# A change to a kernel

A Trainium2 kernel in raw Bass. Each change is traced through the code before it is run; then its result is given, and at the end why.

## The inputs

From the reference program:

~~~python
D_MODEL = 1024
BATCH = 1
SEQ = 512
DEPTH = 2
MLA_HEADS = 6
MLA_Q_RANK = 384
MLA_KV_RANK = 256
MLA_NOPE = 64
MLA_ROPE = 32
MLA_QK = MLA_NOPE + MLA_ROPE
MLA_V = 64
DIFF_HEADS = 4
DIFF_QK = 64
DIFF_V = 2 * DIFF_QK
GQA_HEADS = 6
GQA_KV_HEADS = 2
GQA_GROUP = GQA_HEADS // GQA_KV_HEADS
GQA_DIM = 64
GRID_W = 64
Q_BLOCK = 128
ROPE_THETA = 10000.0
EPS = 1e-6
FFN_HIDDEN = -(-(8 * D_MODEL) // (3 * 256)) * 256
IN_SIZES = [
    MLA_Q_RANK, MLA_KV_RANK, MLA_ROPE,
    DIFF_HEADS * 2 * DIFF_QK, DIFF_HEADS * 2 * DIFF_QK, DIFF_HEADS * DIFF_V,
    GQA_HEADS * GQA_DIM, GQA_KV_HEADS * GQA_DIM, GQA_KV_HEADS * GQA_DIM,
]
IN_WIDTH = sum(IN_SIZES)
IN_OFFSETS = [int(v) for v in np.cumsum(IN_SIZES)[:-1]]
MIX_WIDTH = MLA_HEADS * MLA_V + DIFF_HEADS * DIFF_V + GQA_HEADS * GQA_DIM
DEPTH_2 = 1
CTX_LEN = 256
CHUNK = 64
GLA_HEADS = 4
GLA_DK = D_MODEL // 2
GLA_DV = D_MODEL
GLA_DK_HEAD = GLA_DK // GLA_HEADS
GLA_DV_HEAD = GLA_DV // GLA_HEADS
GLA_RANK = 16
def setup_inputs(seed=0):
    out = dict(first_inputs(seed))
    for name, value in second_inputs(seed + 1).items():
        if name != "x":
            out[name + "_2"] = value
    return out
def setup_inputs(seed=0):
    import zlib
    import numpy as np
    out = dict(_drawn_inputs(seed))
    spreads = {}
    factors = {'mla_q_norm': 8.0,
     'mla_kv_norm': 5.486,
     'mla_q_gain': 8.0,
     'mla_k_gain': 8.0,
     'gqa_q_gain': 8.0,
     'gqa_k_gain': 8.0,
     'mlstm_conv_w_2': 7.554,
     'mlstm_conv_b_2': 8.0,
     'mlstm_norm_g_2': 3.428}
    for name, (base, spread) in spreads.items():
        noise = np.random.default_rng([zlib.crc32(name.encode()), seed]).standard_normal(out[name].shape)
        drawn = base * np.exp(spread * noise) if base else spread * noise
        out[name] = jnp.asarray(drawn.astype(out[name].dtype))
    for name, factor in factors.items():
        out[name] = (out[name] * factor).astype(out[name].dtype)
    return out
~~~

## The kernel

This version passes the check below. Parts that the changes do not touch are left out, as marked.

~~~python
import numpy as np
from itertools import chain
from contextlib import ExitStack
import concourse.bass as bass
from concourse import mybir
F32 = mybir.dt.float32
ALU = mybir.AluOpType
ACT = mybir.ActivationFunctionType
AX = mybir.AxisListType
D, S, L, P = 1024, 512, 2, 128
KT, TT = D // P, S // P
EPS = 1e-6
AH, AR, AC, AN, AQK, AV = 6, 384, 256, 64, 96, 64
RD = AQK - AN
BH, BD, BV = 4, 64, 128
GH, GK, GD = 6, 2, 64
# ... lines 17 to 19 left out
FT = FF // P
CT = 256 // P
NH2, DK, DV = 4, 128, 256
CH = 64
SEQ2 = 256 + S
NC2 = SEQ2 // CH
RANK = 16
O_GLA = (0, 512, 1024, 2048)
O_LR = 3072
O_ML = (3104, 3616, 4128, 5152)
O_GATES = 6176
O_BR = 6192
class Program:
    def __init__(self, engine, chain=None):
        self.e, self.chain, self.seen = engine, chain, {}
    def more(self, sem, k=1):
        self.seen[sem] = self.seen.get(sem, 0) + k
        self.e.wait_ge(sem, self.seen[sem])
    def do(self, ins, sem=None):
        sem = sem or self.chain
        ins.then_inc(sem, 1)
        self.more(sem)
    def also(self, sem):
        self.e.sem_inc(sem, 1)
    def release(self, sem):
        self.also(sem)
        self.seen[sem] = self.seen.get(sem, 0) + 1
class Banks:
    def __init__(self, banks, filled, emptied):
        self.banks, self.filled, self.emptied, self.n = banks, filled, emptied, 0
    def fill(self, engine):
        if self.n >= len(self.banks):
            engine.wait_ge(self.emptied, self.n - len(self.banks) + 1)
        self.n += 1
        return self.banks[(self.n - 1) % len(self.banks)]
    def take(self, engine):
        self.n += 1
        engine.wait_ge(self.filled, self.n)
        return self.banks[(self.n - 1) % len(self.banks)]
def build(nc, A, out):
    ctx = ExitStack()
    with ctx:
        def sb(name, shape, dt=F32):
            return ctx.enter_context(nc.sbuf_tensor(name, shape, dt))
# ... lines 64 to 70 stand in the diff
        eps = sb("eps", [P, 1])
        ropeA = C[:, 0:256].rearrange("p (a b c) -> p a b c", a=4, b=2)
# ... lines 73 to 89 left out
        mod = sb("mod", [P, 48, 2])
        gm = sb("gm", [P, 3, KT])
        dec = sb("dec", [P, 2, NC2])
        ssg = sb("ssg", [P, TT])
        rsg = sb("rsg", [P, TT])
# ... lines 95 to 111 left out
        NSLOT, SLOT = 3, 4096
        with ExitStack() as mixing:
# ... lines 114 to 128 stand in the diff
        xL0 = sb("xL0", [P, KT // 2, S], FR)
        hH = sb("hH", [P, FT, S], FR)
        hL = sb("hL", [P, FT, S], FR)
        xL1 = sb("xL1", [P, KT // 2, S], FR)
        kept = sb("kept", [P, 2048])
        FP = 2 * KT * P
# ... lines 135 to 140 stand in the diff
        vtmp = R[:, 10752:11904].rearrange("p (a c) -> p a c", a=2)
        ptmp = R[:, 11904:12288].rearrange("p (a c) -> p a c", a=2)
# ... lines 143 to 151 left out
        Pb = R[:, 24576:25600].rearrange("p (a c) -> p a c", a=2)
        PTb = R[:, 25600:26624].rearrange("p (a c) -> p a c", a=2)
# ... lines 154 to 158 left out
        def x_high(k):
            return UP[:, k, 256:768]
# ... lines 161 to 170 left out
        N_DIFF, N_PAIR = BH * TT, (BH + GH // 2 + AH // 2) * TT
        FAMILY = ["diff"] * N_DIFF + ["gqa"] * (GH // 2 * TT) + ["mla"] * (AH // 2 * TT)
# ... lines 173 to 176 left out
        ITEMS = [item for p_ in sorted(BESIDE) for item in BESIDE[p_]]
# ... lines 178 to 196 left out
        VA, VB, VG = 0, AH * AV, AH * AV + BH * BV
        Y = R[:, 0:4096].rearrange("p (a c) -> p a c", a=KT)
        YM = R[:, 4096:8192].rearrange("p (a c) -> p a c", a=KT)
# ... lines 200 to 253 left out
        rB = [ring_rows for ring_rows in (R[0:NH2, m_rows:m_rows + 768],
                                          R[0:NH2, m_rows + 768:m_rows + 1536])]
# ... lines 256 to 264 stand in the diff
        A_BANKS_2 = A_BANKS + [SP[0][:, 0, :]]
# ... lines 266 to 276 left out
        ADA = [(m, 0) for m in range(16)] + [(m, 1) for m in range(16)] + [(m, 0) for m in range(16, 48)]
# ... lines 278 to 281 left out
        w_in = [sem(f"w_in{i}") for i in range(NSLOT)]
        read_by = []
        a_full, a_free = sem("a_full"), sem("a_free")
# ... lines 285 to 290 stand in the diff
        gate_full, gate_scaled = sem("gate_full"), sem("gate_scaled")
        wo_in = sem("wo_in")
        root_ready = sem("root_ready")
        xn_ready = sem("xn_ready")
        x_ready = sem("x_ready")
# ... lines 296 to 314 left out
        ada_summed, ada_full, ada_read = sem("ada_summed"), sem("ada_full"), sem("ada_read")
        wh_ready, wl_ready, half_read = sem("wh_ready"), sem("wl_ready"), sem("half_read")
# ... lines 317 to 321 left out
        vec_in, tab_in, ctx_in = sem("vec_in"), sem("tab_in"), sem("ctx_in")
        cs_ready, mod_ready = sem("cs_ready"), sem("mod_ready")
        ctx_ready = sem("ctx_ready")
# ... lines 325 to 328 left out
        og_ready, og_root, og_normed, y_ready = sem("og_ready"), sem("og_root"), sem("og_normed"), sem("y_ready")
# ... lines 330 to 334 left out
        gate_ready, gate_used, br_ready = sem("gate_ready"), sem("gate_used"), sem("br_ready")
        def slot(i, k, c, off=0):
            return ring[:, i, off:off + k * c].rearrange("p (k c) -> p k c", k=k)
        def cols(w, a, b):
            return w.rearrange("(k p) c -> p k c", p=P)[:, :, a:b]
# ... lines 340 to 343 left out
        NF = FT + 2 * KT
# ... lines 345 to 347 left out
        before = []
# ... lines 349 to 356 left out
        W_IN = (quarter_pieces("diff_qk", c1, 2 * BH * BV)
# ... lines 358 to 361 left out
        def piece_parts(i, n):
            h = SLOT // 2
            return [ring_parts[:, i, o:o + KT * n].rearrange("p (k c) -> p k c", k=KT) for o in (h, 0)]
# ... lines 365 to 372 left out
        def layer_pieces(l):
            w = A["w_in"][l]
            for _, a, n in W_IN:
                yield lambda i, a=a, n=n: [(slot(i, KT, n), cols(w, a, a + n))]
# ... lines 377 to 380 left out
        def piece_landed(l, j):
# ... lines 382 to 385 left out
            return j % NSLOT, 16 * n
# ... lines 387 to 415 stand in the diff
            u = ap.unsqueeze(at)
# ... lines 417 to 458 left out
            return list(range(6)) if d == 0 else [1, 0] + list(range(5, 1, -1))
# ... lines 460 to 471 stand in the diff
                for half in range(2):
# ... lines 473 to 477 left out
        def _(pool):
            pg = Program(pool, pool_step)
            n = 0
            def small(dst, src):
                nonlocal n
                pool.dma_start(dst, src, allow_slow_non_contiguous=True).then_inc(const_in, 16)
                n += 1
# ... lines 485 to 590 left out
            pool.dma_start(tribias, A["c_tribias"]).then_inc(tab_in, 16)
            pool.dma_start(tri, A["c_tri"]).then_inc(tab_in, 16)
            pool.dma_start(pick, A["c_pick"]).then_inc(tab_in, 16)
# ... lines 594 to 606 stand in the diff
            fold_squares()
        @block.tensor
        def _(pe):
            pp = Program(pe)
            ab, db = Banks(A_BANKS, a_full, a_free), Banks(DB_RING, d_full, d_free)
            piece = 0
            got = [0] * NSLOT
            def weights(dmas=1):
                nonlocal piece
                i = piece % NSLOT
                got[i] += 16 * dmas
                pe.wait_ge(w_in[i], got[i])
                piece += 1
                return i
            def mm(o, a, b, first, last):
                return nc.tensor.matmul(o, a, b, start=first, stop=last)
# ... lines 623 to 626 left out
            def run(steps):
                for _ in steps:
                    pass
            def transposes(views, rows_):
# ... lines 631 to 633 left out
                ins.then_inc(a_full, 1)
            pe.wait_ge(x_in[0], 32)
            for k in range(KT):
                if k == KT // 2:
# ... lines 638 to 654 stand in the diff
                        pp.more(folded, KT - 2)
# ... lines 656 to 661 left out
            def folded_sums(total, last):
                two_sums(ab.fill(pe), total, last).then_inc(a_full, 1)
# ... lines 664 to 667 left out
            def spread_roots(n):
                bank = db.fill(pe)
                pp.more(diag_ready)
                mm(bank[:, 0:n], ones[:, :], dg[:, 0:n], True, True).then_inc(d_full, 1)
# ... lines 672 to 712 left out
                def beside(p_):
                    for item in BESIDE.get(p_, ()):
                        n = ITEMS.index(item)
                        if item == "gk":
                            pe.wait_ge(gT_ready, (l + 1) * TT)
                        if item == "mq0":
                            pe.wait_ge(aT_ready, (l + 1) * TT)
                        bank = id(ITEM_BANK[n])
                        part_transposes(l, item, released[bank])
                        released[bank] = (qk_ready, done + n + 1)
# ... lines 723 to 886 left out
            def ffn(l):
# ... lines 888 to 951 left out
                if l < L:
                    pe.wait_ge(ada_read, (l + 1) * N_ADA)
            for l in range(L):
                layer(l)
# ... lines 956 to 967 stand in the diff
                    for t in range(CT):
# ... lines 969 to 1015 stand in the diff
                    next(steps, None)
            def no_projections(name, m=0):
# ... lines 1018 to 1027 left out
            def gla_scan(h, d, nxt):
                _, _, v_, _ = head(h)
# ... lines 1030 to 1040 left out
                for c in order:
                    b_, t = c % 2 * CH, c // 2
# ... lines 1043 to 1049 left out
                for j in range(TT):
# ... lines 1051 to 1056 left out
                    ins.then_inc(d_full, 1)
            def head_outputs():
                pp.more(og_normed)
                for m in range(2):
                    bank = db.fill(pe)
# ... lines 1062 to 1073 stand in the diff
                decay_inputs(h, 1)
                if h + 1 < NH2:
# ... lines 1076 to 1080 left out
                run(nxt("v", 1))
                gla_scan(h, 0, nxt)
# ... lines 1083 to 1093 stand in the diff
            for g in range(4):
                job(ab, lambda b: b[0:NH2, 0:256], [(ident[0:16, 4 * g:4 * g + 4], G16[:, 0:256])])
# ... lines 1096 to 1102 stand in the diff
            pp.more(rows_exp, 2)
            bank = db.fill(pe)
# ... lines 1105 to 1108 left out
            ins.then_inc(d_full, 1)
            def mlstm_scan(h, d, nxt):
                q_, k_, v_, _ = head(h)
# ... lines 1112 to 1136 left out
                pe.wait_ge(a_free, transposed)
# ... lines 1138 to 1141 left out
                pp.more(sc_ready)
                pp.more(st_ready)
# ... lines 1144 to 1159 stand in the diff
                run(nxt("v", 0))
                mlstm_scan(h, 0, nxt)
                mlstm_scan(h, 1, nxt)
# ... lines 1163 to 1187 stand in the diff
            for t in range(TT):
                for half in range(2):
# ... lines 1190 to 1192 left out
                    ins.then_inc(a_full, 1)
        @block.sync
        def _(sp):
            sp.dma_start(ident[:, :], A["c_ident"][:, :]).then_inc(x_in[0], 16)
            for a in range(2):
                half = slice(a * D // 2, (a + 1) * D // 2)
                sp.dma_start(xin[:, :, half], A["x"][0].rearrange("(t p) c -> p t c", p=P)[:, :, half]).then_inc(x_in[a], 16)
            base = 0
            def load(j, piece):
                i = j % NSLOT
                if j >= NSLOT:
                    sp.wait_ge(*read_by[base + j - NSLOT])
                for dst, src in piece(i):
# ... lines 1206 to 1212 stand in the diff
                        sp.wait_ge(first_wl_ready, 1)
                    elif q >= 2:
                        sp.wait_ge(wl_ready, g - 1 - l // L)
                    r = raws[:, g % 2, :]
                    if q < FT:
                        for a in range(2):
                            sp.dma_start(r[:, a * KT * P:(a + 1) * KT * P].rearrange("p (k c) -> p k c", k=KT),
                                         cols(up_down[0], a * FF + q * P, a * FF + (q + 1) * P)).then_inc(raw_in[g % 2], 16)
# ... lines 1221 to 1224 left out
                    if ada_at(l, q) is not None:
# ... lines 1226 to 1228 left out
                        sp.dma_start(ada_half(a).rearrange("p (k c) -> p k c", k=KT),
                                     cols(A["w_ada_2"][0], ADA[a][0] * P, (ADA[a][0] + 1) * P)).then_inc(ada_in[a % 2], 16)
            for l in range(L):
                for j, piece in enumerate(layer_pieces(l)):
                    if l > 0 and j == 0:
                        sp.wait_ge(wl_ready, l * NF - 1)
                    if l > 0 and j == 1:
                        sp.wait_ge(*f_by[l * NF - 1])
                    load(j, piece)
                sp.wait_ge(ot_full, (l + 1) * (N_PAIR - N_DIFF) // TT)
                for dst, src in wo_piece(l, *WO[-1])(None):
# ... lines 1240 to 1248 stand in the diff
        def _(act):
            ap = Program(act, act_step)
# ... lines 1251 to 1263 left out
            def high_tile(dst, k):
                ap.more(scaled)
                ap.do(f(dst, Pb[:, k % 2, :], ACT.Copy), high_ready)
# ... lines 1267 to 1293 left out
            def root(nt=TT):
                bank = ab.take(act)
                ap.do(f(rt[:, 0:nt], bank[:, 0:nt], ACT.Sqrt, bias=eps[:, :], scale=1.0 / D), a_free)
                ap.also(root_ready)
# ... lines 1298 to 1464 left out
            def ffn_silu(l):
                for q in range(NF):
# ... lines 1467 to 1488 left out
                    if l + 1 < L and q == NF - 2:
                        act.wait_ge(wl_ready, (l + 1) * NF)
# ... lines 1491 to 1496 left out
                layer(l)
# ... lines 1498 to 1511 stand in the diff
                q_, k_, v_, g_ = head(h)
                mlstm = h >= NH2
                for name, m in jobs:
                    if h >= 2:
                        act.wait_ge(y_ready, h - 1)
                    bank = ab.take(act)
                    if name == "v":
                        copy_out(v_[:, m, 0:DV], bank[:, 0:DV], a_free)
                    elif name == "gate":
                        ap.do(f(g_[:, m, :], bank[:, :], ACT.Sigmoid if mlstm else ACT.Silu), a_free)
                        if m == 1 and not mlstm:
                            ap.also(head_in)
                    elif mlstm:
                        a_, n = (1, 512) if name == "q" else ((515, 256), (773, 512))[m]
                        copy_out(raw[:, a_:a_ + n], bank[:, 0:n], a_free)
                        if name == "k" and m == 1:
                            ap.also(raw_ready)
                    elif name == "q":
                        ap.do(f(q_, bank[:, :], ACT.Copy, scale=float(DK) ** -0.5), a_free)
                    else:
                        a_, n = ((0, 256), (256, 512))[m]
                        copy_out(k_[:, a_:a_ + n], bank[:, 0:n], a_free)
            def decay_exponents(h, d, beside=()):
# ... lines 1535 to 1545 left out
                last = W3.rearrange("p (c l) -> p c l", l=CH)[:, :, CH - 1 if d == 0 else 0]
# ... lines 1547 to 1554 left out
            def head_norm(scratch):
                ap.more(og_ready)
# ... lines 1557 to 1563 stand in the diff
                decay_exponents(h, 1, [("k", 0)] if n_ < NH2 else ())
                if n_ < NH2:
# ... lines 1566 to 1603 left out
                def beside(*jobs):
                    if h + 1 < NH2:
                        evacuate(NH2 + h + 1, *jobs)
# ... lines 1607 to 1634 left out
        def _(dve):
# ... lines 1636 to 1650 left out
            def set_lambda():
                dve.wait_ge(lam_exp, 1)
                for l in range(L):
                    vp.do(v.tensor_tensor(lams[:, l, 0:1], lams[:, l, 3:4], lams[:, l, 2:3], ALU.subtract))
# ... lines 1655 to 1665 stand in the diff
                for k in range(KT):
                    vp.do(v.scalar_tensor_tensor(dst[:, k, :], src[:, k, :], gain(k), inv, ALU.mult, ALU.mult),
                          xn_ready if shift is None else None)
                    if shift is not None:
                        vp.do(v.tensor_scalar(dst[:, k, :], dst[:, k, :], shift(k), None, ALU.add), xn_ready)
                vp.release(d_free)
# ... lines 1672 to 1680 left out
            def low(l, item):
# ... lines 1682 to 1828 left out
            inv = PTb[:, 0, :]
            def scaled_products(l):
                for j in range(FT):
# ... lines 1832 to 1838 left out
                    vp.also(silu_used)
                    split_low(l, j + 2)
# ... lines 1841 to 1849 stand in the diff
                for k in range(KT):
                    t = Pb[:, k % 2, :]
                    vp.do(v.scalar_tensor_tensor(t, xT[:, k, :], gain(k), inv, ALU.mult, ALU.mult),
                          scaled if shift is None else None)
                    if shift is not None:
                        vp.do(v.tensor_scalar(t, t, shift(k), None, ALU.add), scaled)
                    if k >= 1:
                        low(k - 1)
                low(KT - 1)
                vp.release(d_free)
# ... lines 1860 to 1863 left out
            def split(high, low, value, sem):
                vp.do(v.tensor_copy(high, value))
                vp.do(v.tensor_tensor(low, value, high.bitcast(F32), ALU.subtract), sem)
# ... lines 1867 to 1897 left out
            sh1, sc1, g1, sh2, sc2, g2 = range(0, 48, KT)
            dve.wait_ge(vec_in, 16 * N_VEC)
            dve.wait_ge(ada_read, len(ADA))
# ... lines 1901 to 1909 stand in the diff
            vp.do(v.memset(seg[:, 0:SEQ2:CH], 0.0))
            def decays(h, d):
                q_, k_, _, _ = head(h)
# ... lines 1913 to 1921 left out
                last = b[:, :, CH - 1 if d == 0 else 0]
# ... lines 1923 to 2058 left out
            for h in range(NH2):
# ... lines 2060 to 2063 left out
                head_outputs(h, 4, YM)
            for m in range(KT):
# ... lines 2066 to 2074 stand in the diff
                vp.do(v.scalar_tensor_tensor(xm, bank[:, :].rearrange("p (c r) -> p r c", r=8), mod[:, g1 + m, 0:1], xm,
                                             ALU.mult, ALU.add), d_free)
# ... lines 2077 to 2082 left out
def constants():
    f = np.float32
    def cs(pos, dim):
        inv = (f(1) / np.power(f(10000.0), np.arange(0, dim, 2, dtype=f) / f(dim))).astype(f)
# ... lines 2087 to 2100 left out
    bias = np.stack([np.where(fwd, 0, -1e30), np.where(bwd, 0, -1e30)], 1).astype(f)
# ... lines 2102 to 2127 left out
~~~

## The check

Each version is built for the chip and then run in the instruction-level simulator with its race detector on. The run must end, and the outputs must be finite and agree with the reference within bounds. A version can fail by a data race, a semaphore race, a deadlock, NaN or inf, wrong values, a read of memory that it has not written, or a refusal by the build. The simulator fills memory that was never written with NaN and refuses most reads of bytes that still belong to an earlier tile. The race detector takes semaphore waits and drains, with what follows from them, as order. Queue order serves between TensorE's matmuls and transposes, except in the row-tile case below; on another engine it does not order a compute instruction's write after an earlier compute instruction's read, whatever the distance. It also counts as data races, when nothing orders them, two engines on one PSUM bank and 32-partition quadrant, reads included; two matmuls from different row tiles of one tiling mode into one bank and quadrant; and two Pool instructions in which different Q7 cores both read or both write the same 16 partitions, the cores being counted from each operand's start partition. A wait on an engine's compute instruction covers its earlier compute instructions. Most reads of SBUF or PSUM bytes last written under another tensor's name are refused, padding included.

## Change 1, to the kernel above

~~~diff
--- before.py
+++ after.py
@@ -64,7 +64,6 @@
         def sem(name):
             return ctx.enter_context(nc.semaphore(name))
         xT = sb("xT", [P, KT, S])
-        spare = sb("spare", [P, 2, KT * P])
         C = sb("C", [P, 2944])
         ident = sb("ident", [P, P])
         ones = sb("ones", [P, P])
@@ -114,15 +113,20 @@
             U = mixing.enter_context(nc.sbuf_tensor("U", [P, KT, 768], F32))
             R = mixing.enter_context(nc.sbuf_tensor("R", [P, 26624], F32))
             ring = mixing.enter_context(nc.sbuf_tensor("ring", [P, NSLOT, SLOT], F32))
+            spare = mixing.enter_context(nc.sbuf_tensor("spare", [P, 2, KT * P], F32))
         with ExitStack() as parts:
             UP = parts.enter_context(nc.sbuf_tensor("U_parts", [P, KT, 768], mybir.dt.float32r))
             QK_AT = 14208
             parts.enter_context(nc.sbuf_tensor("R_beside", [P, 26624], F32))
             ring_parts = parts.enter_context(nc.sbuf_tensor("ring_parts", [P, NSLOT, SLOT], mybir.dt.float32r))
+            spare_parts = parts.enter_context(nc.sbuf_tensor("spare_parts", [P, KT, 256], mybir.dt.float32r))
         with ExitStack() as stacked:
             stacked.enter_context(nc.sbuf_tensor("U_under", [P, KT, 768], F32))
             stacked.enter_context(nc.sbuf_tensor("R_under", [P, QK_AT], F32))
             QKP = stacked.enter_context(nc.sbuf_tensor("QK_parts", [P, 20, S], mybir.dt.float32r))
+        with ExitStack() as late:
+            late.enter_context(nc.sbuf_tensor("U_late", [P, KT, 768], F32))
+            R_parts = late.enter_context(nc.sbuf_tensor("R_parts", [P, 26624], mybir.dt.float32r))
         xn = U[:, :, 256:768]
         FR = mybir.dt.float32r
         xH = sb("xH", [P, KT, S], FR)
@@ -135,6 +139,7 @@
         raws = sb("raws", [P, 2, FP])
         wH = sb("wH", [P, 2, FP], FR)
         wL = sb("wL", [P, 2, FP], FR)
+        sb("spare_held", [P, 2, KT * P])
         T = R[:, 0:4608].rearrange("p (t c) -> p t c", t=TT)
         Tg = R[:, 4608:6656].rearrange("p (t c) -> p t c", t=TT)
         V = R[:, 6656:10752].rearrange("p (t c) -> p t c", t=TT)
@@ -256,9 +261,17 @@
         rM = [R[0:NH2, m_rows + 1536:m_rows + 2304],
               R[0:NH2, m_rows + 2304:m_rows + 3072]]
         rT = R[0:NH2, at:at + 768]
-        ctxin = R[:, 14208:16256].rearrange("p (t c) -> p t c", t=CT)
-        ctxT = R[:, 16256:18304].rearrange("p (k c) -> p k c", k=KT)
-        U0 = U[:, :, 0:256]
+        ctxin = spare
+        ctxT = R[:, 18304:20352].rearrange("p (k c) -> p k c", k=KT)
+        LR_AT, GATES_AT = 15884, 26136
+        BR_HIGH, BR_LOW = [R_parts[:, a:a + KT * S].rearrange("p (k c) -> p k c", k=KT) for a in (8192, 12288)]
+        LATE_AT = 16384
+        def u_low(k):
+            return ring_parts[:, 2, k * S:(k + 1) * S]
+        def ctx_high_part(k):
+            return UP[:, k, 0:256]
+        def ctx_low_part(k):
+            return spare_parts[:, k, :]
         psum = [ctx.enter_context(nc.psum_tensor(f"ps{i}", [P, 512], F32)) for i in range(4)]
         SP = [ctx.enter_context(nc.psum_tensor(f"scores{i}", [P, 2, 512], F32)) for i in range(2)]
         A_BANKS, D_BANKS = psum[0:2], psum[2:4]
@@ -285,6 +298,11 @@
         d_full, d_free = sem("d_full"), sem("d_free")
         act_step, dve_step, pool_step = sem("act_step"), sem("dve_step"), sem("pool_step")
         setup = sem("setup")
+        piece_in = [sem(f"piece_in{i}") for i in range(4)]
+        br_in = [sem("br_in0"), sem("br_in1")]
+        lr_in, gates_in = sem("lr_in"), sem("gates_in")
+        piece_split, lr_split, gates_split = sem("piece_split"), sem("lr_split"), sem("gates_split")
+        ctx_root, ctx_inverse, ctx_split = sem("ctx_root"), sem("ctx_inverse"), sem("ctx_split")
         sq_ready, folded = sem("sq_ready"), sem("folded")
         sums_full, spread_full, inv_copied = sem("sums_full"), sem("spread_full"), sem("inv_copied")
         token_inv_ready, lat_eps_ready = sem("token_inv_ready"), sem("lat_eps_ready")
@@ -387,29 +405,37 @@
         def ada_at(l, q):
             a = l * N_ADA + q - ADA_FIRST
             return a if l < L and 0 <= q - ADA_FIRST < N_ADA else None
-        def second_pieces():
-            w = A["w_in_2"][0]
-            yield lambda i: [(slot(i, KT, 32), cols(w, O_LR, O_LR + 32))]
-            for o in (O_GLA, O_ML):
-                for h in range(NH2):
-                    if o is O_ML and h == 1:
-                        yield lambda i: [(slot(i, KT, 16), cols(w, O_GATES, O_GATES + 16))]
-                    gate = lambda i, h=h, o=o: [(slot(i, KT, DV), cols(w, o[3] + h * DV, o[3] + (h + 1) * DV))]
-                    if o is O_ML and h == 0:
-                        yield gate
-                    yield lambda i, h=h, o=o: [
-                        (slot(i, KT, DK, 0), cols(w, o[0] + h * DK, o[0] + (h + 1) * DK)),
-                        (slot(i, KT, DK, KT * DK), cols(w, o[1] + h * DK, o[1] + (h + 1) * DK)),
-                        (slot(i, KT, DV, 2 * KT * DK), cols(w, o[2] + h * DV, o[2] + (h + 1) * DV))]
-                    if o is O_GLA or h > 0:
-                        yield gate
-            for m in range(KT):
-                yield lambda i, m=m: [
-                    (slot(i, KT, P, n * KT * P), cols(src, a + m * P, a + (m + 1) * P))
-                    for n, (src, a) in enumerate(((w, O_BR), (A["w_br_gla_2"][0], 0), (w, O_BR + D), (A["w_br_mlstm_2"][0], 0)))]
-            for j in range(2):
-                yield lambda i, j=j: [(slot(i, KT, 512), cols(A["w_out_2"][0], j * 512, (j + 1) * 512))]
-        PROJECTIONS = [("q", 0), ("k", 0), ("k", 1)] + [("v", t) for t in range(6)] + [("gate", 0), ("gate", 1)]
+        SECOND = ([(name, h) for h in range(NH2) for name in ("qk", "v", "gate")]
+                  + [("v", NH2), ("gate", NH2), ("qk", NH2)]
+                  + [(name, h) for h in range(NH2 + 1, 2 * NH2) for name in ("qk", "v", "gate")])
+        N_PROJ = len(SECOND)
+        SECOND += [("branch", m) for m in range(KT)] + [("out", j) for j in range(4)]
+        PLACE = [j % 2 for j in range(N_PROJ)] + [(0, 2, 3)[j % 3] for j in range(KT + 4)]
+        def place_parts(i, raw_at=None, n=256):
+            if i < 2:
+                return slot(i, KT, n), *piece_parts(i, n)
+            at_ = LATE_AT + (i - 2) * SLOT
+            a, b = [slice(o, o + KT * n) for o in (at_, at_ + SLOT // 2)]
+            return [t.rearrange("p (k c) -> p k c", k=KT) for t in (R[:, a], R_parts[:, b], R_parts[:, a])]
+        def small_parts(at_, n):
+            a, b = slice(at_, at_ + KT * n), slice(at_ + KT * n, at_ + 2 * KT * n)
+            return [t.rearrange("p (k c) -> p k c", k=KT) for t in (R[:, a], R_parts[:, b], R_parts[:, a])]
+        def second_dmas(j):
+            (name, h), w = SECOND[j], A["w_in_2"][0]
+            dst = place_parts(PLACE[j])[0]
+            if name == "branch":
+                return [(dst[:, :, n * P:(n + 1) * P], cols(w, O_BR + n * D + h * P, O_BR + n * D + (h + 1) * P)) for n in range(2)]
+            if name == "out":
+                return [(dst, cols(A["w_out_2"][0], h * 256, (h + 1) * 256))]
+            o, h = (O_GLA, O_ML)[h // NH2], h % NH2
+            if name == "qk":
+                return [(dst[:, :, n * DK:(n + 1) * DK], cols(w, o[n] + h * DK, o[n] + (h + 1) * DK)) for n in range(2)]
+            n = 2 if name == "v" else 3
+            return [(dst, cols(w, o[n] + h * DV, o[n] + (h + 1) * DV))]
+        read_second, branch_read = [None] * len(SECOND), []
+        def branch_raw(m, n):
+            return slot(1, KT, P, m % 2 * (SLOT // 2) + n * KT * P)
+        PROJECTIONS = [("q", 0), ("k", 1), ("k", 0)] + [("v", t) for t in range(6)] + [("gate", 0), ("gate", 1)]
         N_CONST = 4 + L * (6 + 1 + 4)
         N_VEC = 1 + 5 + 3 + 1 + 2 + 1
         def bc(ap, n, at):
@@ -460,12 +486,11 @@
         ptile = R[:, g_at + 3840:g_at + 4352]
         assert g_at + 4352 <= 26496
         gla_squares, mlstm_squares = R[:, g_at + 3584:g_at + 3840], kdm[:, 0:DV]
-        vtmp2 = R[:, 12288:12800].rearrange("p (a c) -> p a c", a=1)
-        BR = R[:, 8192:8192 + 4096].rearrange("p (k c) -> p k c", k=KT)
         POOL_TILES = 4
         def permute(pg, e, k, scratch):
-            pg.do(e.tensor_copy(scratch.rearrange("p (c r) -> p c r", r=8), xn[:, k, :].rearrange("p (r c) -> p c r", c=64)))
-            pg.do(e.tensor_copy(xn[:, k, :], scratch))
+            for part in (x_high(k), u_low(k)):
+                pg.do(e.tensor_copy(scratch.rearrange("p (c r) -> p c r", r=8), part.bitcast(F32).rearrange("p (r c) -> p c r", c=64)))
+                pg.do(e.tensor_copy(part, scratch))
         def finish_act(act, ap, ab, f):
             ysb = R[:, 14208:14208 + TT * D].rearrange("p (t c) -> p t c", t=TT)
             for t in range(TT):
@@ -594,13 +619,34 @@
             pg.do(nc.gpsimd.memset(wup, 0.0))
             for d in range(2):
                 pool.dma_start(wup[d * RANK:(d + 1) * RANK, d, :], A["gla_w_up_2"][0, d]).then_inc(tab_in, 16)
-            pg.more(x_ready, KT)
-            pool.dma_start(ctxin, A["ctx_2"][0].rearrange("(t p) c -> p t c", p=P)).then_inc(ctx_in, 16)
+            landed = [0] * 4
+            def split_piece(j):
+                i = PLACE[j]
+                landed[i] += 16 * len(second_dmas(j))
+                pool.wait_ge(piece_in[i], landed[i])
+                raw_, high, low = place_parts(i)
+                pg.do(nc.gpsimd.tensor_copy(high, raw_))
+                pg.do(nc.gpsimd.tensor_tensor(low, raw_, high.bitcast(F32), ALU.subtract), piece_split)
+            def split_small(came, at_, n_, done):
+                pool.wait_ge(came, 16)
+                raw_, high, low = small_parts(at_, n_)
+                pg.do(nc.gpsimd.tensor_copy(high, raw_))
+                pg.do(nc.gpsimd.tensor_tensor(low, raw_, high.bitcast(F32), ALU.subtract), done)
+            pool.wait_ge(wl_ready, L * NF)
+            split_piece(0)
+            split_small(lr_in, LR_AT, 2 * RANK, lr_split)
+            for j in range(1, 4):
+                split_piece(j)
+            split_small(gates_in, GATES_AT, 16, gates_split)
+            for j in range(4, SECOND.index(("gate", NH2))):
+                split_piece(j)
             pool.wait_ge(head_in, NH2)
             for k in range(POOL_TILES):
                 permute(pg, nc.gpsimd, k, ptile)
             pg.also(u_permuted)
-            pg.seen[sq_ready] = (2 * L + 1) * KT
+            for j in range(SECOND.index(("gate", NH2)), len(SECOND)):
+                split_piece(j)
+            pg.seen[sq_ready] = 2 * L * KT
             pg.seen[folded] = 2 * L * (KT - 2)
             fold_squares()
             first_low(L)
@@ -638,17 +684,6 @@
                     pe.wait_ge(x_in[1], 16)
                 transposes([xin[:, t, k * P:(k + 1) * P] for t in range(TT)], P)
             pe.wait_ge(setup, 2)
-            def norm_sums(src, nt, ks, bank=None):
-                if bank is None:
-                    bank = ab.fill(pe)
-                for k in ks:
-                    pp.more(sq_ready)
-                    for t in range(nt):
-                        ins = nc.tensor.matmul(bank[:, t:t + 1], src(k)[:, t * P:(t + 1) * P], ones[:, 0:1],
-                                               start=k == 0 and t == 0, stop=k == KT - 1, skip_group_check=True)
-                    if k == KT - 1:
-                        ins.then_inc(a_full, 1)
-                return bank
             def two_sums(bank, total, last):
                 for n, square in enumerate((total, last)):
                     if n == 0:
@@ -956,12 +991,32 @@
             pe.wait_ge(a_free, ab.n)
             ab.banks = A_BANKS_2
             piece = 0
-            Xc = lambda k: U0[:, k, :]
+            XP = lambda k: (x_high(k), u_low(k))
+            XcP = lambda k: (ctx_high_part(k), ctx_low_part(k))
             def job(ring_, o, pairs):
                 bank = ring_.fill(pe)
                 group(ring_, o(bank), pairs).then_inc(ring_.filled, 1)
+            def parts_steps(o, a, b, on_tile=None):
+                for k in range(KT):
+                    if on_tile:
+                        on_tile()
+                    (ah, al), (bh, bl) = a(k), b(k)
+                    mm(o, ah, bh, k == 0, False)
+                    mm(o, ah, bl, False, False)
+                    yield mm(o, al, bh, False, k == KT - 1)
+            def parts_job(ring_, o, a, b, on_tile=None):
+                bank = ring_.fill(pe)
+                for ins in parts_steps(o(bank), a, b, on_tile):
+                    pass
+                ins.then_inc(ring_.filled, 1)
+            def small(at_, n):
+                _, high, low = small_parts(at_, n)
+                return lambda k: (high[:, k, :], low[:, k, :])
+            def piece_columns(j, a, n):
+                _, high, low = place_parts(PLACE[j])
+                return lambda k: (high[:, k, a:a + n], low[:, k, a:a + n])
             spread_roots(S)
-            pe.wait_ge(ctx_in, 16)
+            pp.more(ctx_ready, CT)
             for kp in range(4):
                 bank = ab.fill(pe)
                 for k in range(2):
@@ -969,47 +1024,25 @@
                         ins = nc.tensor.transpose(bank[:, k * 256 + t * P:k * 256 + (t + 1) * P],
                                                   ctxin[:, t, (2 * kp + k) * P:(2 * kp + k + 1) * P], ident[:, :])
                 ins.then_inc(a_full, 1)
-            norm_sums(Xc, CT, range(KT))
-            spread_roots(256)
-            pp.more(xn_ready, KT)
-            i = weights()
-            w = slot(i, KT, 32)
-            job(ab, lambda b: b[0:32, :], [(w[:, k, :], X(k)) for k in range(KT)])
-            pp.more(xn_ready, KT)
-            job(ab, lambda b: b[0:32, 0:256], [(w[:, k, :], Xc(k)) for k in range(KT)])
-            read_by.append((a_full, ab.n))
-            pe.wait_ge(tab_in, 80)
-            def projections(gates_first=False):
-                at_slot, entry = [None, None], [None, None]
-                def piece_of(part):
-                    if at_slot[part] is None:
-                        at_slot[part], entry[part] = weights((3, 1)[part]), len(read_by)
-                        read_by.append(None)
+            pe.wait_ge(lr_split, 1)
+            parts_job(ab, lambda b: b[0:32, :], small(LR_AT, 2 * RANK), XP, lambda: pp.more(xn_ready))
+            def projections(h):
                 def steps(name, m=0):
-                    part = 1 if name == "gate" else 0
-                    if gates_first:
-                        piece_of(1)
-                    piece_of(part)
-                    i = at_slot[part]
+                    j = SECOND.index(("qk" if name in "qk" else name, h))
+                    pe.wait_ge(piece_split, j + 1)
                     bank = ab.fill(pe)
-                    if name == "q":
-                        o, pairs = bank[:, :], [(slot(i, KT, DK)[:, k, :], X(k)) for k in range(KT)]
-                    elif name == "k":
-                        w = slot(i, KT, DK, KT * DK)
-                        o = bank[:, 0:256] if m == 0 else bank[:, :]
-                        pairs = [(w[:, k, :], (Xc, X)[m](k)) for k in range(KT)]
-                    elif name == "v":
-                        w = slot(i, KT, DV, 2 * KT * DK)
-                        f_, t = (Xc, m) if m < CT else (X, m - CT)
-                        o, pairs = bank[:, 0:DV], [(f_(k)[:, t * P:(t + 1) * P], w[:, k, :]) for k in range(KT)]
+                    if name == "v":
+                        f_, t = (XcP, m) if m < CT else (XP, m - CT)
+                        o, a, b = bank[:, 0:DV], lambda k: [x[:, t * P:(t + 1) * P] for x in f_(k)], piece_columns(j, 0, DV)
                     else:
-                        o, pairs = bank[:, :], [(slot(i, KT, DV)[:, k, m * P:(m + 1) * P], X(k)) for k in range(KT)]
-                    for k, (a_, b_) in enumerate(pairs):
-                        ins = mm(o, a_, b_, k == 0, k == KT - 1)
-                        if k == KT - 1:
-                            ins.then_inc(a_full, 1)
-                            read_by[entry[part]] = (a_full, ab.n)
+                        of_context = name == "k" and m == 0
+                        o, b = bank[:, 0:256] if of_context else bank[:, :], XcP if of_context else XP
+                        a = piece_columns(j, DK if name == "k" else m * P, P)
+                    for ins in parts_steps(o, a, b):
+                        done = ins
                         yield
+                    done.then_inc(a_full, 1)
+                    read_second[j] = (a_full, ab.n)
                 return steps
             def some(steps, n):
                 for _ in range(n):
@@ -1062,12 +1095,17 @@
                     for t in range(TT):
                         ins = nc.tensor.transpose(bank[:, t * P:(t + 1) * P], og[:, t, m * P:(m + 1) * P], ident[:, :])
                     ins.then_inc(d_full, 1)
-            first = projections()
-            for name, m in PROJECTIONS:
+            first = projections(0)
+            for name, m in PROJECTIONS[:2]:
+                run(first(name, m))
+            pp.more(xn_ready, KT // 2)
+            parts_job(ab, lambda b: b[0:32, 0:256], small(LR_AT, 2 * RANK), XcP)
+            pe.wait_ge(tab_in, 80)
+            for name, m in PROJECTIONS[2:]:
                 run(first(name, m))
             pe.wait_ge(a_free, ab.n)
             for h in range(NH2):
-                nxt = projections(h == NH2 - 1)
+                nxt = projections(h + 1)
                 decay_inputs(h, 0)
                 if h + 1 < NH2:
                     run(nxt("q"))
@@ -1083,11 +1121,9 @@
                 gla_scan(h, 1, nxt)
                 run(nxt("gate", 1))
                 head_outputs()
-            i = weights()
-            w = slot(i, KT, 16)
-            job(ab, lambda b: b[0:16, 0:256], [(w[:, k, :], Xc(k)) for k in range(KT)])
-            job(ab, lambda b: b[0:16, :], [(w[:, k, :], X(k)) for k in range(KT)])
-            read_by.append((a_full, ab.n))
+            pe.wait_ge(gates_split, 1)
+            parts_job(ab, lambda b: b[0:16, 0:256], small(GATES_AT, 16), XcP)
+            parts_job(ab, lambda b: b[0:16, :], small(GATES_AT, 16), XP)
             gates_out = ab.n
             run(nxt("q"))
             pe.wait_ge(a_free, gates_out)
@@ -1096,7 +1132,7 @@
                 job(ab, lambda b: b[0:NH2, :], [(ident[0:16, 4 * g:4 * g + 4], G16[:, 256:768])])
             run(nxt("k", 0))
             run(nxt("k", 1))
-            nxt = projections()
+            nxt = projections(NH2 + 1)
             run(nxt("q"))
             run(nxt("k", 0))
             run(nxt("k", 1))
@@ -1144,16 +1180,16 @@
                 for j in range(TT):
                     s_ = mlstm_order(d).index(CT + j)
                     job(db, lambda b: b[:, 0:DV + 1], [(SCm[:, j, :], v_[:, CT + j, :]), (qi[:, j * P:(j + 1) * P], STm[:, s_, :])])
-            def branch_weights(i):
-                return [slot(i, KT, P, n * KT * P) for n in range(4)]
-            def branch_gates(i, n):
-                w = branch_weights(i)[2 * n]
-                job(ab, lambda b: b[:, :], [(w[:, k, :], X(k)) for k in range(KT)])
+            def branch_gates(m, n):
+                j = N_PROJ + m
+                pe.wait_ge(piece_split, j + 1)
+                parts_job(ab, lambda b: b[:, :], piece_columns(j, n * P, P), XP)
+                read_second[j] = (a_full, ab.n)
             for h in range(NH2):
                 if h == 0:
                     pe.wait_ge(emc_ready, 1)
                 else:
-                    nxt = projections() if h + 1 < NH2 else no_projections
+                    nxt = projections(NH2 + h + 1) if h + 1 < NH2 else no_projections
                     run(nxt("q"))
                     run(nxt("k", 0))
                     run(nxt("k", 1))
@@ -1163,25 +1199,24 @@
                 if h + 1 < NH2:
                     run(nxt("gate", 1))
                 else:
-                    i = weights(4)
-                    branch_gates(i, 0)
+                    branch_gates(0, 0)
                 head_outputs()
             pp.more(y_ready, 2 * NH2)
             for m in range(KT):
                 if m > 0:
-                    i = weights(4)
-                    branch_gates(i, 0)
-                w = branch_weights(i)
-                job(db, lambda b: b[:, :], [(w[1][:, k, :], Y[:, k, :]) for k in range(KT)])
-                branch_gates(i, 1)
-                job(db, lambda b: b[:, :], [(w[3][:, k, :], YM[:, k, :]) for k in range(KT)])
-                read_by.append((d_full, db.n))
+                    branch_gates(m, 0)
+                pe.wait_ge(br_in[m % 2], 32 * (m // 2 + 1))
+                job(db, lambda b: b[:, :], [(branch_raw(m, 0)[:, k, :], Y[:, k, :]) for k in range(KT)])
+                branch_gates(m, 1)
+                job(db, lambda b: b[:, :], [(branch_raw(m, 1)[:, k, :], YM[:, k, :]) for k in range(KT)])
+                branch_read.append((d_full, db.n))
             pp.more(br_ready, KT)
-            for j in range(2):
-                i = weights()
-                for m in range(4):
-                    job(db, lambda b: b[:, :], [(slot(i, KT, 512)[:, k, m * P:(m + 1) * P], BR[:, k, :]) for k in range(KT)])
-                read_by.append((d_full, db.n))
+            for m in range(KT):
+                j = N_PROJ + KT + m // 2
+                pe.wait_ge(piece_split, j + 1)
+                parts_job(db, lambda b: b[:, :], piece_columns(j, m % 2 * P, P), lambda k: (BR_HIGH[:, k, :], BR_LOW[:, k, :]))
+                read_second[j] = (d_full, db.n)
+            read_by.append((d_full, db.n))
             ffn(L)
             spread_roots(S)
             pp.more(xn_ready, KT)
@@ -1206,7 +1241,10 @@
                     sp.dma_start(dst, src).then_inc(w_in[i], 16)
             def load_ffn(l):
                 up_down = FFN_W[l]
-                sp.wait_ge(*read_by[base + (before[l] - base - 1) // NSLOT * NSLOT])
+                if l < L:
+                    sp.wait_ge(*read_by[base + (before[l] - base - 1) // NSLOT * NSLOT])
+                else:
+                    sp.wait_ge(*read_second[max(j for j in range(len(SECOND)) if PLACE[j] == 0)])
                 for q in range(NF):
                     g = l * NF + q
                     if l == L and q == 2:
@@ -1240,9 +1278,41 @@
                     sp.dma_start(dst, src).then_inc(wo_in, 16)
                 load_ffn(l)
                 base = before[l]
+            last = [None] * 4
+            def load_second(j):
+                i = PLACE[j]
+                if last[i] is not None:
+                    sp.wait_ge(*read_second[last[i]])
+                elif i >= 2:
+                    sp.wait_ge(y_ready, 2 * NH2)
+                last[i] = j
+                for dst, src in second_dmas(j):
+                    sp.dma_start(dst, src).then_inc(piece_in[i], 16)
+            def load_branch(m):
+                sp.wait_ge(*(branch_read[m - 2] if m >= 2 else read_second[N_PROJ - 1]))
+                for n, w in enumerate((A["w_br_gla_2"], A["w_br_mlstm_2"])):
+                    sp.dma_start(branch_raw(m, n), cols(w[0], m * P, (m + 1) * P)).then_inc(br_in[m % 2], 16)
+            for t in range(CT):
+                sp.wait_ge(ada_read, len(ADA) - 1 + t)
+                sp.dma_start(ctxin[:, t, :], A["ctx_2"][0][t * P:(t + 1) * P, :]).then_inc(ctx_in, 16)
+            sp.wait_ge(wl_ready, L * NF - 1)
+            load_second(0)
             sp.wait_ge(*f_by[L * NF - 1])
-            for j, piece in enumerate(second_pieces()):
-                load(j, piece)
+            sp.dma_start(small_parts(LR_AT, 2 * RANK)[0], cols(A["w_in_2"][0], O_LR, O_LR + 2 * RANK)).then_inc(lr_in, 16)
+            for j in range(1, N_PROJ + 1):
+                load_second(j)
+                if j == 3:
+                    sp.dma_start(small_parts(GATES_AT, 16)[0], cols(A["w_in_2"][0], O_GATES, O_GATES + 16)).then_inc(gates_in, 16)
+            load_branch(0)
+            load_branch(1)
+            load_second(N_PROJ + 1)
+            load_second(N_PROJ + 2)
+            for m in range(2, KT):
+                load_branch(m)
+                if m + 1 < KT:
+                    load_second(N_PROJ + m + 1)
+            for j in range(N_PROJ + KT, len(SECOND)):
+                load_second(j)
             load_ffn(L)
             sp.wait_ge(out_done, 16)
         @block.scalar
@@ -1498,14 +1568,24 @@
             act.wait_ge(vec_in, 16 * N_VEC)
             root()
             ab.banks = A_BANKS_2
-            for kp in range(4):
-                bank = ab.take(act)
-                ap.do(f(ctxT[:, 2 * kp:2 * kp + 2, :], bank[:, :].rearrange("p (k c) -> p k c", k=2), ACT.Copy), a_free)
-            ap.also(ctx_ready)
+            act.wait_ge(ctx_in, 16 * CT)
+            for t in range(CT):
+                ap.do(f(ctxT[:, 0:4, :].rearrange("p k c -> p (k c)"), ctxin[:, t, :], ACT.Square, accum_out=ssg[:, t:t + 1]))
+            ap.do(f(rsg[:, 0:CT], ssg[:, 0:CT], ACT.Sqrt, bias=eps[:, :], scale=1.0 / D), ctx_root)
+            ap.more(ctx_inverse)
+            for t in range(CT):
+                ap.do(f(ctxin[:, t, :], ctxin[:, t, :], ACT.Copy, scale=rsg[:, t:t + 1]), ctx_ready)
             for k in range(KT):
-                ap.do(f(U0[:, k, :], ctxT[:, k, :], ACT.Square), sq_ready)
-            root(CT)
-            for a, n in ((256, 512), (0, 256)):
+                high_tile(x_high(k), k)
+                if k % 2 == 0:
+                    bank = ab.take(act)
+                half = bank[:, k % 2 * 256:(k % 2 + 1) * 256]
+                gain, shift = gm[:, 1, k:k + 1], mod[:, k, 1:2]
+                ap.do(f(ctxT[:, k, :], half, ACT.Identity, bias=shift, scale=gain))
+                ap.do(f(ctx_high_part(k), half, ACT.Identity, bias=shift, scale=gain), a_free if k % 2 else None)
+                if k % 2:
+                    ap.also(ctx_split)
+            def rank_rows(a, n):
                 bank = ab.take(act)
                 copy_out(lrT[:, a:a + n], bank[0:32, 0:n], a_free)
             def evacuate(h, *jobs):
@@ -1557,7 +1637,10 @@
                 for t in range(TT):
                     ap.do(f(scratch, og[:, t, :], ACT.Square, accum_out=ssg[:, t:t + 1]))
                 ap.do(f(rsg[:, :], ssg[:, :], ACT.Sqrt, bias=eps[:, :], scale=1.0 / DV), og_root)
-            evacuate(0, *PROJECTIONS)
+            rank_rows(256, 512)
+            evacuate(0, *PROJECTIONS[:2])
+            rank_rows(0, 256)
+            evacuate(0, *PROJECTIONS[2:])
             for h in range(NH2):
                 n_ = h + 1
                 decay_exponents(h, 0, [("q", 0)] if n_ < NH2 else ())
@@ -1655,11 +1738,13 @@
                     vp.do(v.tensor_tensor(lams[:, l, 0:1], lams[:, l, 0:1], linit[:, l, 0:1], ALU.subtract))
             squares = 0
             sqn = 0
-            def spread(nt=TT):
+            def spread(nt=TT, beside=None):
                 vp.more(root_ready)
                 vp.do(v.reciprocal(rt[:, 0:nt], rt[:, 0:nt]))
                 vp.do(v.tensor_tensor(dg[:, 0:nt * P].rearrange("p (a b) -> p a b", a=nt), bc(ident[:, :], nt, 1),
                                       bc(rt[:, 0:nt], P, 2), ALU.mult), diag_ready)
+                if beside:
+                    beside()
                 return db.take(dve)[:, 0:nt * P]
             def norm_apply(gain, shift=None, dst=xn, src=xT, nt=TT):
                 inv = spread(nt)
@@ -1841,9 +1926,7 @@
                     vp.do(v.tensor_tensor(t, t, inv, ALU.mult))
                     split(hH[:, j, :], hL[:, j, :], t, h_ready)
             def norm_into_parts(gain, shift, x_l, x_h, beside=None):
-                inv = spread()
-                if beside:
-                    beside()
+                inv = spread(beside=beside)
                 def low(k):
                     vp.more(high_ready)
                     vp.do(v.tensor_tensor(x_l(k), Pb[:, k % 2, :], x_h(k).bitcast(F32), ALU.subtract), xn_ready)
@@ -1901,9 +1984,14 @@
             vp.do(v.tensor_tensor(mod[:, :, :], mod[:, :, :], bc(bada[:, :], 2, 2), ALU.add))
             for j, (g, sc, c) in enumerate(((0, sc1, 0), (0, sc1, 1), (1, sc2, 0))):
                 vp.do(v.scalar_tensor_tensor(gm[:, j, :], mod[:, sc:sc + KT, c], 1.0, vec2[:, g, :], ALU.add, ALU.mult))
-            norm_apply(lambda k: gm[:, 0, k:k + 1], lambda k: mod[:, sh1 + k, 0:1])
-            vp.more(ctx_ready)
-            norm_apply(lambda k: gm[:, 1, k:k + 1], lambda k: mod[:, sh1 + k, 1:2], U0, ctxT, CT)
+            def context_root():
+                vp.more(ctx_root)
+                vp.do(v.reciprocal(rsg[:, 0:CT], rsg[:, 0:CT]), ctx_inverse)
+            norm_into_parts(lambda k: gm[:, 0, k:k + 1], lambda k: mod[:, sh1 + k, 0:1], u_low, x_high, context_root)
+            vp.more(ctx_split, KT // 2)
+            for k in range(0, KT, 2):
+                two = slice(k, k + 2)
+                vp.do(v.tensor_tensor(spare_parts[:, two, :], ctxT[:, two, :], UP[:, two, 0:256].bitcast(F32), ALU.subtract), xn_ready)
             vp.do(v.memset(SC, 0.0))
             dve.wait_ge(tab_in, 80)
             vp.do(v.memset(seg[:, :], 1.0))
@@ -2066,9 +2154,10 @@
                 for n in range(2):
                     bank = db.take(dve)
                     vp.more(gate_ready)
-                    vp.do(v.tensor_tensor((BR if n == 0 else vtmp2)[:, m if n == 0 else 0, :], Pb[:, n, :], bank[:, :], ALU.mult), d_free)
+                    vp.do(v.tensor_tensor(PTb[:, n, :], Pb[:, n, :], bank[:, :], ALU.mult), d_free)
                     vp.also(gate_used)
-                vp.do(v.tensor_tensor(BR[:, m, :], BR[:, m, :], vtmp2[:, 0, :], ALU.add), br_ready)
+                vp.do(v.tensor_tensor(PTb[:, 0, :], PTb[:, 0, :], PTb[:, 1, :], ALU.add))
+                split(BR_HIGH[:, m, :], BR_LOW[:, m, :], PTb[:, 0, :], br_ready)
             for m in range(KT):
                 bank = db.take(dve)
                 xm = xT[:, m, :].rearrange("p (r c) -> p r c", c=64)
~~~

### Trace

1. Hunks in order.
   - `spare` (2048 floats) moves from the front of the plain allocations to the end of `mixing`. `spare_parts`, `R_parts` and `spare_held` are added.
   - `ctxin` becomes `spare`, `ctxT` moves to R 18304:20352, and `LR_AT`, `GATES_AT`, `BR_HIGH`, `BR_LOW`, `LATE_AT` and `u_low` are new.
   - 14 semaphores are added.
   - `second_pieces` becomes `SECOND`, `PLACE` and their DMA helpers.
   - `permute` works on high and low parts.
   - Pool splits the pieces.
   - PE uses three products per k and loses `norm_sums`.
   - SP gets new load loops.
   - Act normalises the context per token, and the first head's order changes.
   - DVE uses `norm_into_parts` with a hook inside `spread`, and the branch sum goes through PTb.

2. Space and aliasing. `mixing` is 6144+26624+12288+2048 = 47104 floats. The plain tensors over it, with FF = 2816 and FT = 22, are xH 4096, xL0 2048, hH 11264, hL 11264, xL1 2048, kept 2048, and raws, wH and wL 4096 each. That is 45056, and `spare_held` makes 47104. `spare_held` therefore covers exactly `spare`, and the total has not grown. `spare_parts` follows UP, R_beside and ring_parts at offset 45056, the same bytes. `R_parts` follows 6144 floats, as R does. Relative to mixing, raws is ring slot 0, wH is slot 1, wL is slot 2, and kept is Pb with PTb.

3. Context load. SP waits `ada_read` at 63 for t=0 and 64 for t=1. ADA has 64 entries alternating over two halves, so entry 62 has left half 0 and entry 63 half 1. `ctx_in` reaches 32, and Act waits for `16 * CT` = 32. This is the full count, as the Trainium skill's DMA page requires.

4. Context root. Act writes the squares to `ctxT[:, 0:4, :]`, 1024 elements, matching `ctxin[:, t, :]`. Could these bytes (offset 24448, inside hL) still be read? Act has passed `root()`, whose bank needs squares of the final x, and so every down matmul. Closed. Act signals `ctx_root` and waits for `ctx_inverse`. DVE reaches `context_root` after `diag_ready` and before `db.take`. PE's spread matmul needs only `diag_ready`. There is no cycle. Each Act step waits for its own semaphore, so `rsg` and `ssg` are ordered.

5. Context transposes. PE waits `pp.more(ctx_ready, CT)`, 2 increments, then fills four banks. Act alternates `high_tile(x_high(k), k)` with the halves of those banks. At k=0 it needs `scaled` 1, and DVE computes k=0 and k=1 before it waits for `high_ready` 1. k=2 rewrites Pb[0] after `low(0)`. At k=7 `low(7)` follows the loop. The bank is freed at odd k, on the second half's last read. `gm` and `mod` were written by DVE before `ctx_inverse`. Closed.

6. Low context. Four `ctx_split` increments meet `vp.more(ctx_split, KT // 2)`. DVE then overwrites spare under `spare_parts`. PE's transposes were received by Act before those increments, so the old reads are over. `xn_ready` gets 8 from the latent part and 4 from the context. PE waits for 8 through `on_tile`, then for `KT // 2`. The counts agree.

7. First head order. PE runs lr on x, q, k1, lr on context, k0, v0 to v5 and the gates. Act runs `rank_rows(256, 512)`, `PROJECTIONS[:2]`, `rank_rows(0, 256)` and the rest. They match. Whether q's and k's destinations touch LR 15884:16396 or ctxT rests on left-out offsets; no conflict is printed.

8. First pieces. `load_second(0)` writes slot 0, 0:2048, which is raws half 0. SP waits for `wl_ready` 75 (NF=38, L*NF=76). The last g, 75, uses half 1, so half 0 is free. Pool waits for 76 before it writes the high part at 2048:4096. Piece 1 into wH follows `f_by[75]`. Could u_low, in wL, be overwritten too early? DVE writes it after the root, after all FFN matmuls. Closed.

9. Slot cycle. Piece j of the 24 projections uses slot j%2 and waits for `read_second[j-2]`. The order at the turn is 12 = v of head 4, 13 = gate, 14 = qk. PE runs v and gate during h=3 and q and k afterwards, so it matches. Each piece's last read sets its entry. Pool's counts: qk has two DMAs, 32; the others 16. `piece_split` rises by one per piece in j order and PE waits for j+1.

10. Pool waits for `head_in` 4 after splitting piece 12. Is that a cycle? Head 3's gate is piece 11, already split, and piece 12 needs only the read of piece 10. Head 3's gates are evacuated in iteration h=2. No cycle. That wait also covers PE's GLA reads of x before `permute` rewrites both parts. Each part goes through the scratch with a wait after every step.

11. Generator. `done.then_inc(a_full, 1)` now runs after the eighth yield; before, it ran ahead of it. Does a caller stop after exactly eight `next` calls? `run` exhausts the generator, and every printed projection uses `run`. The interleaved use inside the scans is left out, so this stays a residual risk.

12. Gates region. GATES_AT 26136:26392 lies in PTb row 1. The `ptile` end is printed only as at most 26496 through `g_at`, so disjointness cannot be settled. PTb row 1 is written in the branch loop, long after PE read the gates.

13. Branches. `PLACE` for 24 to 35 is 0,2,3 repeating. Slots 2 and 3 cover R 16384:24576 and their first load waits for `y_ready` 8, after all head outputs. BR_LOW ends at 16384, where they begin. Branch raws use slot 1 after `read_second[23]`, and `br_in[m % 2]` is awaited at 32*(m//2+1): 32 for m=0, 64 for m=2, 128 for m=7. `load_branch(m)` waits for m-2. Piece 27 waits for 24, which m=0 reads; 31 waits for 28, read at m=4. No cycle. The out pieces 32 to 35 give two column blocks each, 8 jobs. Piece 35 waits for 32, read by the first two jobs.

14. Branch sum. DVE writes PTb rows 0 and 1, adds, then splits with `br_ready` on the low part. Eight increments meet `pp.more(br_ready, KT)`. PE reads BR_HIGH and BR_LOW under the name that wrote them.

15. FFN(L). `load_ffn(L)` waits for piece 33, the last in slot 0. Squares: the context's 8 are removed on Act, on PE and in Pool's absolute count (40 to 32). The added `read_by` entry marks the last out read. In `spread` the hook moves ahead of `db.take`; a left-out caller's hook could be affected if it takes a bank, and none is printed that does.

16. Names. Raw DMAs rewrite whole 2048-float halves under R or ring before Pool reads them there; high and low are read under the parts names. Pool touches only SBUF, and its in-place subtract reads and writes the same elements.

17. Weighing. No printed line gives a failure. The residual risks are the left-out offsets around GATES_AT and LR_AT and the late `then_inc`. The riskiest new access printed is piece 0 over raws, closed by `sp.wait_ge(wl_ready, L * NF - 1)` and Pool's `pool.wait_ge(wl_ready, L * NF)`. The forecast is a pass.

Verdict before the run: it passes the check (chance of passing: 76 in 100).

### Result

The version passed the check. It also gave the right result on a Trainium2 chip.

## Why change 1 passed

A near version deadlocked:

~~~text
DeadlockException: Deadlock detected!
simulate(): machine quiescent with 40 timeline(s) still parked — deadlock:
  core 0 I-14316: parked on SemWait { wait: SyncWait { sync_type: semaphore, id: 131, ant_name: Some("folded"), wait_mode: sem_ge_imm, wait_value: Some(30), wait_reg: None }, receive_overhead_ns: 29 }
  core 0 I-1516: parked on SemWait { wait: SyncWait { sync_type: semaphore, id: 130, ant_name: Some("sq_ready"), wait_mode: sem_ge_imm, wait_value: Some(41), wait_reg: None }, receive_overhead_ns: 8 }
[cut]
~~~

From that version to this one:

~~~diff
--- before.py
+++ after.py
@@ -647,5 +647,5 @@
             for j in range(SECOND.index(("gate", NH2)), len(SECOND)):
                 split_piece(j)
-            pg.seen[sq_ready] = (2 * L + 1) * KT
+            pg.seen[sq_ready] = 2 * L * KT
             pg.seen[folded] = 2 * L * (KT - 2)
             fold_squares()
~~~

The tightest place is Pool's absolute count before its last two calls of `fold_squares()`. The old kernel raised `sq_ready` once per context tile in Act's removed loop `ap.do(f(U0[:, k, :], ctxT[:, k, :], ACT.Square), sq_ready)`, 8 times, and `pg.seen[sq_ready] = (2 * L + 1) * KT`, which is 40, counted them. The change computes the context root with `accum_out=ssg[:, t:t + 1]` and never signals `sq_ready`. So Pool must start from `pg.seen[sq_ready] = 2 * L * KT`, 32. The neighbouring `pg.seen[folded] = 2 * L * (KT - 2)`, 24, also stands for four norms.

The near version kept 40. Its message shows a wait on `sq_ready` for 41, the first square of the next fold at that base, and another on `folded` for 30, which is 24 plus 6. The first is likely Pool in `fold_squares()`, the second PE at `pp.more(folded, KT - 2)`; the message names no engine. The 8 squares of that fold bring the total from 32 to 40. The squares of the final fold come only after the FFN, which needs this norm, so 41 never comes.

The rule is from the code: a wait on an absolute count must not exceed the increments that remain and can come before it. In the old kernel the context squares made 40 right.

The trace in hindsight. The forecast was right. Step 15 decided it: the context's 8 squares leave Act, PE and "Pool's absolute count (40 to 32)". It did not work out that a stale 40 would wait for 41.

Step 4 is false in "PE's spread matmul needs only `diag_ready`". `spread_roots` first calls `db.fill(pe)`, which also waits for `d_free`. That adds no cycle here, since the bank's earlier release does not depend on the hook.

Steps 7, 11 and 12 left doubts about the LR and gates offsets and the late `then_inc`. The simulator pass settles them for the check, and the chip run gave the right result. Steps 3 and 10 also rested on left-out lines, for `ada_half` and for the head's last gate read.

To carry over. When a change removes instructions that raise a shared semaphore, recount every absolute base for it, such as `pg.seen[...]`, in the other engines' programs, as well as the waits deleted beside them.
